# A change to a kernel

A Trainium2 kernel in raw Bass for eight cores. Each change is traced through the code before it is run; then its result is given, and at the end why.

## The inputs

From the reference program:

~~~python
D_MODEL = 1024
BATCH = 1
SEQ = 512
DEPTH = 1
RMS_EPS = 1e-6
N_MOD = 6
POOL_WINDOWS = (2, 4, 8, 16)
POOL_WIDTH = D_MODEL // 2
POOL_GROUP = POOL_WIDTH // len(POOL_WINDOWS)
MLA_HEADS = 8
QK_NOPE = D_MODEL // 16
QK_ROPE = D_MODEL // 32
V_HEAD = D_MODEL // 16
Q_LORA = D_MODEL // 4
KV_LORA = D_MODEL // 8
ROPE_THETA = 10000.0
Q_BLOCK = 128
MLA_WIDTH = MLA_HEADS * V_HEAD
IN_WIDTH = POOL_WIDTH + Q_LORA + KV_LORA + QK_ROPE + 2 * D_MODEL
PEER_HEADS = 8
PEER_KEYS = 128
PEER_EXPERTS = PEER_KEYS * PEER_KEYS
PEER_QUERY = 256
PEER_TOPK = 16
PEER_CHUNK = 128
kernel_name = "hybrid_pool_mla_peer_block"
_drawn_inputs = setup_inputs
def setup_inputs(seed: int = 0) -> dict:
    key = jax.random.key(seed)
    ks = jax.random.split(key, 24)
    L, D = DEPTH, D_MODEL
    def nrm(k, shape, scale):
        return jax.random.normal(k, shape, jnp.float32) * scale
    def gain(k, shape):
        return 1.0 + nrm(k, shape, 0.01)
    return {
        "x": nrm(ks[0], (BATCH, SEQ, D), 1.0),
        "c": nrm(ks[1], (BATCH, D), 1.0),
        "w_ada": nrm(ks[2], (L, D, N_MOD * D), 0.5 * D ** -0.5),
        "b_ada": nrm(ks[3], (L, N_MOD * D), 0.01),
        "g_pre1": gain(ks[4], (L, D)),
        "g_post1": gain(ks[5], (L, D)),
        "w_in": nrm(ks[6], (L, D, IN_WIDTH), D ** -0.5),
        "w_pool_group": nrm(ks[7], (L, len(POOL_WINDOWS), POOL_GROUP, POOL_GROUP), POOL_GROUP ** -0.5),
        "pool_scale": 1.0 + nrm(ks[8], (L, POOL_WIDTH), 0.1),
        "w_pool_o": nrm(ks[9], (L, POOL_WIDTH, D), POOL_WIDTH ** -0.5),
        "g_q_lat": gain(ks[10], (L, Q_LORA)),
        "w_q_up": nrm(ks[11], (L, Q_LORA, MLA_HEADS * (QK_NOPE + QK_ROPE)), Q_LORA ** -0.5),
        "g_kv_lat": gain(ks[12], (L, KV_LORA)),
        "w_kv_up": nrm(ks[13], (L, KV_LORA, MLA_HEADS * (QK_NOPE + V_HEAD)), KV_LORA ** -0.5),
        "w_mla_o": nrm(ks[14], (L, MLA_WIDTH, D), MLA_WIDTH ** -0.5),
        "w_out": nrm(ks[15], (L, D, D), D ** -0.5),
        "g_pre2": gain(ks[16], (L, D)),
        "g_post2": gain(ks[17], (L, D)),
        "w_query": nrm(ks[18], (L, D, PEER_HEADS * PEER_QUERY), D ** -0.5),
        "sub_keys1": nrm(ks[19], (L, PEER_HEADS, PEER_KEYS, PEER_QUERY // 2), (PEER_QUERY // 2) ** -0.5),
        "sub_keys2": nrm(ks[20], (L, PEER_HEADS, PEER_KEYS, PEER_QUERY // 2), (PEER_QUERY // 2) ** -0.5),
        "expert_u": nrm(ks[21], (L, PEER_EXPERTS, D), D ** -0.5),
        "expert_v": nrm(ks[22], (L, PEER_EXPERTS, D), 0.1),
    }
def setup_inputs(seed=0):
    import zlib
    import numpy as np
    out = dict(_drawn_inputs(seed))
    spreads = {}
    factors = {'g_pre1': 3.284, 'g_post1': 3.279, 'g_q_lat': 8.0, 'g_kv_lat': 6.67, 'g_post2': 8.0}
    for name, (base, spread) in spreads.items():
        noise = np.random.default_rng([zlib.crc32(name.encode()), seed]).standard_normal(out[name].shape)
        drawn = base * np.exp(spread * noise) if base else spread * noise
        out[name] = __import__('jax').numpy.asarray(drawn.astype(out[name].dtype))
    for name, factor in factors.items():
        out[name] = (out[name] * factor).astype(out[name].dtype)
    return out
~~~

## The kernel

This version passes the check below. Parts that the changes do not touch are left out, as marked.

~~~python
from contextlib import ExitStack
import concourse.bass as bass
from concourse import mybir
F32 = mybir.dt.float32
U32 = mybir.dt.uint32
ALU = mybir.AluOpType
ACT = mybir.ActivationFunctionType
AX_X = mybir.AxisListType.X
CORES = 8
P = 128
SEQ, D = 512, 1024
TOK = SEQ // CORES
ND = D // P
HALF = 512
POOL_G = 4
PAST = 16
WIN = PAST + TOK
Q_LORA, KV_LORA, ROPE = 256, 128, 32
KVR = KV_LORA + ROPE
LATW = KVR + Q_LORA
HEADS, NOPE, VH = 8, 64, 64
QK = NOPE + ROPE
PAIRS = HEADS // 2
KCH = SEQ // P
SM_SCALE = float(QK) ** -0.5
EPS = 1e-6
RH, TOPK, KEYS = 8, 16, 128
RPAIRS = RH // 2
SLOTS = RPAIRS * TOPK
NEG = -3.0e38
KH = 2
W_POOL = 0
W_GATE = W_POOL + KH
W_PO = W_GATE + 2 * 2 * KH
W_MO = W_PO + 2
W_OUT = W_MO + 2
W_QUERY = W_OUT + 2 * KH
N_W = W_QUERY + RPAIRS * KH
RING = 8
SHIFT1, SCALE1, GATE1, SHIFT2, SCALE2, GATE2 = range(6)
CHUNKS = [(SCALE1, 0), (SHIFT1, 0), (SCALE1, 1), (SHIFT1, 1)]
CHUNKS += [(vec, half) for vec in (GATE1, SHIFT2, SCALE2, GATE2) for half in range(2)]
N_A = KH * len(CHUNKS)
A_ROWS = KH * 4
A_LAST = N_A - 2 * KH
STREAM = [("A", i) for i in range(A_ROWS)] + [("W", 0), ("W", 1)]
X_AFTER = (("A", 3), ("A", 5))
TABLES_AFTER = ("A", A_ROWS - 1)
STREAM += [("A", i) for i in range(A_ROWS, A_ROWS + 4)] + [("W", i) for i in range(W_GATE, W_GATE + 4)]
for _i in range(4, 8, 2):
    STREAM += [("A", A_ROWS + _i + _j) for _j in range(2)] + [("W", W_GATE + _i + _j) for _j in range(2)]
STREAM += [("W", i) for i in range(W_PO, W_QUERY)]
STREAM += [("A", i) for i in range(A_ROWS + W_PO - W_GATE, A_LAST)]
STREAM += [("W", i) for i in range(W_QUERY, N_W)]
STREAM += [("A", i) for i in range(A_LAST, N_A)]
PLACE = {block: j for j, block in enumerate(STREAM)}
assert len(PLACE) == N_W + N_A
GAINS = (GATE1, SCALE2, GATE2)
ROWS_BANK = (4, 5, 4, 6)
GAIN_BANK = (7, None, 5, 1)
Q_AT = 192
NB = 8
TAB = {}
TABW = 0
for _name, _n in (("wq", 2 * HEADS * P), ("rope_k", 2 * KCH * ROPE), ("wgr", POOL_G * P), ("wv", HEADS * VH),
                  ("band", POOL_G * TOK), ("gkv", KV_LORA), ("rope_q", TOK), ("psc", POOL_G), ("gq", 2), ("place", 1)):
    TAB[_name] = slice(TABW, TABW + _n)
    TABW += _n
KEEPW = 2 * P + TOPK
ROWW = SEQ + 3 * D
LATE_ADA = (6, 9, 12, 15)
assert len(LATE_ADA) == N_A - A_LAST
NWD = 4
def build(nc, xa_in, xw_in, x_rows, cg_in, b_ada, wstream, lat_w, tab_in, k_upT, keep_in, row_in, keys, expert_uv, out):
    base = (nc.sbuf_base + 31) // 32 * 32
    ctx = ExitStack()
    with ctx:
        def sem(name):
            return ctx.enter_context(nc.semaphore(name))
        def at(name, kb, shape, dt=F32):
            return nc.alloc_sbuf_tensor_at(name, shape, dt, offset=base + int(kb * 1024))
        bank = [ctx.enter_context(nc.psum_tensor(f"bank{i}", [P, HALF], F32)) for i in range(8)]
# ... lines 83 to 109 left out
        kvbias = at("kvbias", 83, [P, KVR])
        xpool = at("xpool", 84, [WIN, HALF])
        mx = at("mx", 86, [P, POOL_G, TOK])
        ypT = at("ypT", 87, [P, POOL_G, TOK])
# ... lines 114 to 116 left out
        rq = at("rq", 90, [P, TOK])
        shift_bc = at("shift_bc", 90.5, [P, ND, P])
        sqw = at("sqw", 96.5, [P, ND, WIN])
        rtmp = at("rtmp", 96.5, [P, 2, KCH, ROPE])
        sqk = at("sqk", 97.5, [P, KV_LORA])
        rxw = at("rxw", 99, [P, WIN])
        csm = at("csm", 100.5, [P, 3, ND])
        mcol = at("mcol", 100.59375, [P, 2, ND])
        nmax = at("nmax", 100.71875, [P, PAIRS])
        rsum = at("rsum", 100.75, [P, PAIRS])
        rinv = at("rinv", 100.78125, [P, PAIRS])
        rrow = at("rrow", 100.8125, [P, KCH])
        kss = at("kss", 100.84375, [P, KCH])
        stat = at("stat", 100.875, [P, 8])
        eps = at("eps", 100.90625, [P, 1])
        SSZ, SSH, SSY, SPARE = 0, 1, 2, 3
        ring = at("ring", 101, [P, RING, 4, HALF])
        mod = at("mod", 165, [P, 6, D])
        sg = at("sg", 165, [P, 2, HALF])
        rows = at("rows", 189, [1, ROWW])
        token = rows[:, 0:SEQ]
        gains = rows[:, SEQ:ROWW].rearrange("p (i n) -> p i n", i=3)
        h = at("h", 203, [P, HALF])
        ones = at("ones", 205, [P, P])
        keep = at("keep", 205.5, [P, KEEPW])
        ident = keep[:, 0:P]
        fold = keep[:, P:2 * P]
        iota = keep[:, 2 * P:KEEPW]
        raw = at("raw", 0, [P, NB, 2, D])
        key_sb = at("key_sb", 64, [P, 2 * RH, KEYS])
        wd = at("wd", 72, [P, NWD, TOK])
        actv = at("actv", 73, [P, SLOTS])
        gel = at("gel", 73.25, [P, SLOTS])
        wg = at("wg", 73.5, [P, SLOTS])
        top_v = at("top_v", 73.75, [P, 2, TOPK])
        top_i = at("top_i", 73.875, [P, 2, TOPK], U32)
        top_if = at("top_if", 74, [P, 2, TOPK])
        best_v = at("best_v", 74.125, [P, TOPK])
        best_c = at("best_c", 74.1875, [P, TOPK], U32)
        best_ab = at("best_ab", 74.25, [P, 2, TOPK], U32)
        best_abf = at("best_abf", 74.375, [P, 2, TOPK])
        picks = at("picks", 74.5, [P, 2, TOPK])
        gexp = at("gexp", 74.625, [P, 2, TOPK])
        gsum = at("gsum", 74.75, [P, 2])
        gate = at("gate", 74.8125, [P, 2, TOPK])
        eidx = at("eidx", 75, [P, RPAIRS, TOPK], U32)
        last_idx = at("last_idx", 75.5, [P, 2], U32)
        junk = at("junk", 76, [P, HALF])
        xn2 = at("xn2", 78, [P, HALF])
        xn2d = at("xn2d", 80, [P, 2, HALF])
        mT = at("mT", 84, [P, 4, 2, TOK])
        xn2T = at("xn2T", 86, [P, 4, 2, TOK])
        sc = at("sc", 90.5, [P, RPAIRS, 2, KEYS])
        qT = at("qT", 94.5, [P, 2, 2, TOK])
        sc2 = at("sc2", 95.5, [P, 2, KEYS])
        cand = at("cand", 96.5, [P, 2, TOPK, TOPK])
        qrow = at("qrow", 98.5, [P, 2 * KEYS])
        cand2 = at("cand2", 99.5, [P, TOPK * TOPK])
        s_c = sem("c_loaded")
        s_xw = sem("x_window_loaded")
        s_x = [sem(f"x_loaded{i}") for i in range(2)]
        s_bias = sem("bias_loaded")
# ... lines 179 to 247 left out
        s_mT = sem("mT_ready")
        s_sq = sem("row_squares_summed")
        s_ss = sem("row_squares_folded")
        s_h1 = sem("h_updated")
        s_xn2 = sem("x2_normed")
        s_xtr = sem("x2_transposed")
        s_xT = sem("x2T_ready")
        s_dupp = sem("x2_doubled_psum")
        s_dup = sem("x2_doubled")
        s_qrow = sem("query_rows")
        s_qtr = sem("query_transposed")
        s_qT = sem("query_ready")
        s_scr = sem("scores_psum")
        s_sc = sem("scores_ready")
        s_eidx = sem("experts_picked")
        s_bv = sem("picks_shifted")
        s_ge = sem("picks_exp")
        s_gate = sem("gates_ready")
        s_last_v = sem("last_v_gathered")
        s_got = [sem(f"expert_gathered{i}") for i in range(NB)]
        s_dot = sem("expert_dot")
        s_gelu = sem("expert_gelu")
        s_wg = sem("expert_gated")
        s_wd = sem("expert_weight")
        s_y = sem("expert_added")
        s_fin = sem("out_ready")
        s_out = [sem(f"out_stored{i}") for i in range(2)]
        s_chain = sem("dve_chain")
        halves = [slice(c * HALF, (c + 1) * HALF) for c in range(2)]
        tiles = [slice(e * TOK, (e + 1) * TOK) for e in range(2)]
        block = ctx.enter_context(nc.Block())
        def ring_ready(kind, b):
            j = PLACE[kind, b]
            return s_ring[j % RING], 16 * (j // RING + 1)
        def ring_slot(kind, b):
            return PLACE[kind, b] % RING
        def multiplied(b):
            return s_wused, b + 1
        @block.sync
        def _(sp):
            for j, (kind, b) in enumerate(STREAM):
                if j >= RING:
                    k0, b0 = STREAM[j - RING]
                    sp.wait_ge(s_ada if k0 == "A" else s_wused, b0 + 1)
                sp.dma_start(ring[:, j % RING, :, :], wstream[j].rearrange("p (k n) -> p k n", k=4)
                             ).then_inc(s_ring[j % RING], 16)
                if j == 0:
                    sp.dma_start(xw[:], xw_in).then_inc(s_xw, 16)
                if (kind, b) in X_AFTER:
                    i = X_AFTER.index((kind, b))
                    k = slice(4 * i, 4 * i + 4)
                    sp.dma_start(xa[:, k, :], xa_in[:, k, :]).then_inc(s_x[i], 16)
                    sp.dma_start(latw[:, k, :], lat_w[:, k, :]).then_inc(s_lat_w[i], 16)
                if (kind, b) == TABLES_AFTER:
                    sp.dma_start(tab[:], tab_in).then_inc(s_tab, 16)
                    sp.dma_start(wkT[:], k_upT).then_inc(s_wk, 16)
                    sp.dma_start(keep[:], keep_in).then_inc(s_keep, 16)
                    sp.dma_start(rows[:], row_in).then_inc(s_rows, 16)
                if (kind, b) == ("A", A_ROWS + 5):
                    sp.dma_start(h[:], x_rows).then_inc(s_row, 16)
                if (kind, b) == ("A", A_LAST - 1):
                    sp.wait_ge(s_ctxp, 1)
                    sp.dma_start(key_sb[:], keys).then_inc(s_keys, 16)
            sp.wait_ge(s_fin, 1)
            sp.dma_start(out[:, 0:HALF // 2], h[:, 0:HALF // 2]).then_inc(s_out[0], 16)
            sp.wait_ge(s_out[0], 16)
            sp.wait_ge(s_out[1], 16)
        @block.gpsimd
        def _(pool):
            nc.gpsimd.memset(mod[:, 0:2, :], 0.0).then_inc(s_init, 1)
            nc.gpsimd.memset(ones[:], 1.0).then_inc(s_init, 1)
            nc.gpsimd.memset(mod[:, 2:6, :], 0.0).then_inc(s_init, 1)
            nc.gpsimd.memset(eps[:], EPS).then_inc(s_init, 1)
            for half in range(2):
                for k in range(4 * half, 4 * half + 4):
                    if k == 0:
                        continue
                    pool.wait_ge(s_sqx, k + 1)
                    if k >= 2:
                        pool.wait_ge(s_sqs, k - 1)
                    nc.gpsimd.tensor_tensor(sqx[:, 0, :], sqx[:, 0, :], sqx[:, k, :], ALU.add).then_inc(s_sqs, 1)
                pool.wait_ge(s_modc, 2 * half + 2)
                for k in range(4 * half, 4 * half + 4):
                    nc.gpsimd.tensor_copy(shift_bc[:, k, :], mcol[:, 1, k:k + 1].to_broadcast([P, P])).then_inc(s_sbc, 1)
            for n in range(SLOTS):
                p, k = divmod(n, TOPK)
                if k == 0:
                    pool.wait_ge(s_eidx, p + 1)
                if n >= NB:
                    pool.wait_ge(s_y, n - NB + 1)
                if n < SLOTS - 1:
                    index = bass.IndirectOffsetOnAxis(ap=eidx[:, p, k:k + 1], axis=0)
                    nc.gpsimd.indirect_dma_start(raw[:, n % NB].rearrange("p a d -> p (a d)"), None, expert_uv, index
                                                 ).then_inc(s_got[n % NB], 16)
                    continue
                pool.wait_ge(s_eidx, RPAIRS + 1)
                for i, loaded in enumerate((s_got[n % NB], s_last_v)):
                    index = bass.IndirectOffsetOnAxis(ap=last_idx[:, i:i + 1], axis=0)
                    nc.gpsimd.indirect_dma_start(raw[:, n % NB, i, :], None,
                                                 expert_uv.rearrange("e (i d) -> (e i) d", i=2), index).then_inc(loaded, 16)
        @block.scalar
        def _(act):
            a = nc.scalar
            a.dma_start(csm[:, 0:2, :], cg_in).then_inc(s_c, 16)
            act.wait_ge(s_init, 1)
            a.dma_start(mod[0:1, 0:2, :], b_ada[0:2, :].unsqueeze(0)).then_inc(s_bias, 16)
            act.wait_ge(s_c, 16)
            a.activation(csm[:, 2, :], csm[:, 0, :], ACT.Sigmoid).then_inc(s_sig_c, 1)
            act.wait_ge(s_init, 3)
            a.dma_start(mod[0:1, 2:6, :], b_ada[2:6, :].unsqueeze(0)).then_inc(s_bias_rows, 16)
            act.wait_ge(s_xw, 16)
            a.activation(sqw[:], xw[:], ACT.Square).then_inc(s_sqw, 1)
            act.wait_ge(s_var, 1)
            a.activation(rxw[:], rxw[:], ACT.Sqrt).then_inc(s_std, 1)
            for kh in range(KH):
                act.wait_ge(s_x[kh], 16)
                for k in range(4 * kh, 4 * kh + 4):
                    a.activation(sqx[:, k, :], xa[:, k, :], ACT.Square).then_inc(s_sqx, 1)
                act.wait_ge(s_modc, 2 * kh + 1)
                for k in range(4 * kh, 4 * kh + 4):
# ... lines 368 to 373 left out
            act.wait_ge(s_qraw, 1)
            a.activation(sqq[:], qlT[:], ACT.Square).then_inc(s_qsq, 1)
            for i in range(KCH):
                act.wait_ge(s_lat, i + 1)
                if i:
                    act.wait_ge(s_kss, i)
                a.activation(sqk[:], lat[:, i, 0:KV_LORA], ACT.Square, accum_out=kss[:, i:i + 1]).then_inc(s_kss, 1)
            act.wait_ge(s_var, 3)
            a.activation(kss[:], kss[:], ACT.Sqrt).then_inc(s_std, 1)
# ... lines 383 to 412 left out
            a.activation(mT[:], bank[1][:].rearrange("p (k e t) -> p k e t", k=4, e=2), ACT.Copy).then_inc(s_mT, 1)
            def squares(rows, col):
                a.activation(junk[:], rows, ACT.Square, accum_out=stat[:, col:col + 1]).then_inc(s_sq, 1)
            def sqrt_table():
                a.activation(stat[:, SPARE:SPARE + 1], eps[:], ACT.Sqrt)
            def root(col, n):
                act.wait_ge(s_ss, n)
                a.activation(stat[:, col:col + 1], bank[7][:, 0:1], ACT.Sqrt, bias=eps[:], scale=1.0 / D
                             ).then_inc(s_std, 1)
# ... lines 422 to 426 left out
            act.wait_ge(s_h1, 1)
            act.wait_ge(s_sq, 1)
            squares(h[:], SSH)
            root(SSH, 2)
# ... lines 431 to 445 left out
            def picks_exp(p):
                act.wait_ge(s_bv, p + 1)
                a.activation(gexp[:, 1, :], gexp[:, 0, :], ACT.Exp).then_inc(s_ge, 1)
            query(0)
            for e in range(2):
                act.wait_ge(s_dupp, e + 1)
                a.activation(xn2d[:, e, :], bank[6 if e == 0 else 1][:], ACT.Copy).then_inc(s_dup, 1)
            query(1)
            picks_exp(0)
            query(2)
            query(3)
            for n in range(SLOTS):
                p, k = divmod(n, TOPK)
                col = slice(n, n + 1)
                act.wait_ge(s_dot, n + 1)
                a.activation(gel[:, col], actv[:, col], ACT.Gelu_apprx_tanh).then_inc(s_gelu, 1)
                act.wait_ge(s_gelu, n + 1)
                if k == 0:
                    act.wait_ge(s_gate, p + 1)
                a.activation(wg[:, col], gate[:, p % 2, k:k + 1], ACT.Copy, scale=gel[:, col]).then_inc(s_wg, 1)
                act.wait_ge(s_wg, n + 1)
                if n >= NWD:
                    act.wait_ge(s_y, n - NWD + 1)
                a.activation(wd[:, n % NWD, :], fold[:, 0:TOK], ACT.Copy, scale=wg[:, col]).then_inc(s_wd, 1)
                if k == 3 and p + 1 < RPAIRS:
                    picks_exp(p + 1)
            sqrt_table()
            act.wait_ge(s_y, SLOTS)
            act.wait_ge(s_sq, 2)
            squares(bank[0][:], SSY)
            root(SSY, 3)
            act.wait_ge(s_fin, 2)
            a.dma_start(out[:, HALF // 2:], h[:, HALF // 2:]).then_inc(s_out[1], 16)
        @block.vector
        def _(dve):
            v = nc.vector
            count = [0]
            def link(ins):
                count[0] += 1
                ins.then_inc(s_chain, 1)
                dve.wait_ge(s_chain, count[0])
            def scaled(o, rows, r, g):
                return v.scalar_tensor_tensor(o, rows, r, g, ALU.mult, ALU.mult)
            def mean(o, sums, n):
                v.tensor_scalar(o, sums, 1.0 / n, EPS, ALU.mult, ALU.add).then_inc(s_var, 1)
            def ada_block(i):
                q, kh = divmod(i, KH)
                vec, half = CHUNKS[q]
                m = mod[:, vec, halves[half]]
                dve.wait_ge(*ring_ready("A", i))
                for k in range(4):
                    last = v.scalar_tensor_tensor(m, ring[:, ring_slot("A", i), k, :],
                                                  csm[:, 2, 4 * kh + k:4 * kh + k + 1], m, ALU.mult, ALU.add)
                    if k < 3:
                        link(last)
                last.then_inc(s_ada, 1)
                dve.wait_ge(s_ada, i + 1)
            def ada_columns(q):
                dve.wait_ge(s_adc, q + 1)
                vec, half = CHUNKS[q]
                cols = slice(4 * half, 4 * half + 4)
                if vec == SCALE1:
                    v.scalar_tensor_tensor(mcol[:, 0, cols], bank[7][:, 0:4], 1.0, csm[:, 1, cols], ALU.add, ALU.mult
                                           ).then_inc(s_modc, 1)
                else:
                    v.tensor_copy(mcol[:, 1, cols], bank[7][:, 0:4]).then_inc(s_modc, 1)
            def ada_rows(vec):
                n = (GATE1, SHIFT2, SCALE2, GATE2).index(vec)
                dve.wait_ge(s_adp, n + 1)
                m, s = mod[:, vec, 0:HALF], bank[ROWS_BANK[n]][:]
                if vec == SHIFT2:
                    last = v.tensor_copy(m, s)
                else:
                    link(v.tensor_copy(m, bank[GAIN_BANK[n]][:]))
                    last = v.scalar_tensor_tensor(m, s, 1.0 if vec == SCALE2 else 0.0, m, ALU.add, ALU.mult)
                last.then_inc(s_mod, 1)
# ... lines 522 to 534 left out
            def normed(k):
                v.tensor_scalar(xw[:, k, :], xw[:, k, :], mcol[:, 0, k:k + 1], mcol[:, 1, k:k + 1],
                                ALU.mult, ALU.add).then_inc(s_xn, 1)
            for half in range(2):
                if half:
# ... lines 540 to 557 left out
            for i in range(KCH):
                dve.wait_ge(s_kvp, i + 1)
                v.scalar_tensor_tensor(lat[:, i, :], bank[2 + i][:, 0:KVR], rrow[:, i:i + 1], kvbias[:],
                                       ALU.mult, ALU.add).then_inc(s_lat, 1)
            dve.wait_ge(s_tab, 16)
            dve.wait_ge(s_qsum, 1)
# ... lines 564 to 566 left out
            HR = ROPE // 2
# ... lines 568 to 581 left out
            four = [t.unsqueeze(2).to_broadcast([P, KCH, 4, ROPE]) for t in (rtmp[:, 0], rtmp[:, 1])]
            v.tensor_tensor(kr4[:], four[0], four[1], ALU.add).then_inc(s_kr4, 1)
            dve.wait_ge(s_bias_rows, 16)
            ada_block(8)
            dve.wait_ge(s_qup, 1)
            rot = [NOPE, P]
            v.scalar_tensor_tensor(qh[rot[0]:rot[1]], bank[4][rot[0]:rot[1], :].rearrange("p (h t) -> p h t", h=HEADS),
                                   SM_SCALE, rope_q_sb[rot[0]:rot[1], :].unsqueeze(1).to_broadcast([P - NOPE, HEADS, TOK]),
                                   ALU.mult, ALU.mult).then_inc(s_qrot, 1)
            dve.wait_ge(s_krtr, 1)
            v.tensor_copy(krT[NOPE:P, :], bank[3][NOPE:P, :]).then_inc(s_krT, 1)
# ... lines 593 to 597 left out
            for p in range(PAIRS):
                dve.wait_ge(s_att, p + 1)
                link(v.tensor_tensor(bank[2 + p][:], bank[2 + p][:], mask[:], ALU.add))
                v.tensor_reduce(nmax[:, p:p + 1], bank[2 + p][:], AX_X, ALU.max, negate=True).then_inc(s_max, 1)
            for p in range(PAIRS):
                dve.wait_ge(s_exp, p + 1)
                link(v.reciprocal(rinv[:, p:p + 1], rsum[:, p:p + 1]))
                v.tensor_scalar(pr[:, p, :], pr[:, p, :], rinv[:, p:p + 1], None, ALU.mult).then_inc(s_pn, 1)
            for p in (1, 3):
                dve.wait_ge(s_ptr, p + 1)
# ... lines 608 to 618 left out
            dve.wait_ge(s_sg, 2)
            v.tensor_tensor(sg[:, 0, :], bank[2][:], sg[:, 0, :], ALU.mult).then_inc(s_ma, 1)
            dve.wait_ge(*multiplied(W_MO + 1))
            link(v.tensor_tensor(sg[:, 1, :], bank[3][:], sg[:, 1, :], ALU.mult))
            dve.wait_ge(s_ma, 1)
            v.tensor_tensor(sg[:, 0, :], sg[:, 0, :], sg[:, 1, :], ALU.add).then_inc(s_mg, 1)
            ada_rows(SHIFT2)
            dve.wait_ge(s_mod, 2)
            def rstd_rows(col, n):
                r = stat[:, col:col + 1]
                dve.wait_ge(s_std, n)
                link(v.reciprocal(r, r))
                return r
            link(scaled(xn2[:], bank[2][:], rstd_rows(SSZ, 5), mod[:, GATE1, 0:HALF]))
            dve.wait_ge(s_row, 16)
            v.tensor_tensor(h[:], h[:], xn2[:], ALU.add).then_inc(s_h1, 1)
            for i in range(16, A_LAST):
                ada_block(i)
# ... lines 637 to 639 left out
            link(scaled(xn2[:], h[:], rstd_rows(SSH, 6), mod[:, SCALE2, 0:HALF]))
            v.tensor_tensor(xn2[:], xn2[:], mod[:, SHIFT2, 0:HALF], ALU.add).then_inc(s_xn2, 1)
            def top16(pieces):
                for vals, idx, src, rest in pieces:
# ... lines 644 to 655 left out
            def spread(t, dim):
                return t.unsqueeze(dim).to_broadcast([P, TOPK, TOPK])
            def spread2(t, dim):
                return t.unsqueeze(dim).to_broadcast([P, 2, TOPK, TOPK])
            def route(p):
                dve.wait_ge(s_sc, p + 1)
                top16([(top_v[:, s, :], top_i[:, s, :], sc[:, p, s, :], sc2[:, s, :]) for s in range(2)])
                v.tensor_copy(top_if[:], top_i[:])
                sums = cand[:, 0, :, :]
                link(v.tensor_tensor(sums, spread(top_v[:, 0, :], 2), spread(top_v[:, 1, :], 1), ALU.add))
                top16([(best_v, best_c, sums.rearrange("p a b -> p (a b)"), cand2[:])])
                if p:
                    dve.wait_ge(s_ge, p)
                v.tensor_tensor(gexp[:, 0, :], best_v[:], best_v[:, 0:1].to_broadcast([P, TOPK]), ALU.subtract
                                ).then_inc(s_bv, 1)
                v.tensor_scalar(best_ab[:, 0, :], best_c[:], 4, None, ALU.logical_shift_right)
                link(v.tensor_scalar(best_ab[:, 1, :], best_c[:], TOPK - 1, None, ALU.bitwise_and))
                link(v.tensor_copy(best_abf[:], best_ab[:]))
                for s in range(2):
                    last = v.tensor_tensor(cand[:, s], spread(best_abf[:, s, :], 2), spread(iota, 1), ALU.is_equal)
                link(last)
                for s in range(2):
                    last = v.tensor_tensor(cand[:, s], cand[:, s], spread(top_if[:, s, :], 1), ALU.mult)
                link(last)
                link(v.tensor_reduce(picks[:].rearrange("p s k -> p (s k)"), cand[:].rearrange("p s k a -> p (s k) a"),
                                     AX_X, ALU.add))
                v.scalar_tensor_tensor(eidx[:, p, :], picks[:, 0, :], float(KEYS), picks[:, 1, :], ALU.mult, ALU.add
                                       ).then_inc(s_eidx, 1)
                if p == RPAIRS - 1:
                    dve.wait_ge(s_eidx, RPAIRS)
                    last_pick = eidx[:, p, TOPK - 1:TOPK]
                    v.tensor_scalar(last_idx[:, 0:1], last_pick, 2.0, None, ALU.mult)
                    v.tensor_scalar(last_idx[:, 1:2], last_pick, 2.0, 1.0, ALU.mult, ALU.add).then_inc(s_eidx, 1)
            def gates(p):
                dve.wait_ge(s_ge, p + 1)
                link(v.tensor_reduce(gsum[:, 0:1], gexp[:, 1, :], AX_X, ALU.add))
                link(v.reciprocal(gsum[:, 1:2], gsum[:, 0:1]))
                if p >= 2:
                    dve.wait_ge(s_wg, TOPK * (p - 1))
                v.tensor_scalar(gate[:, p % 2, :], gexp[:, 1, :], gsum[:, 1:2], None, ALU.mult).then_inc(s_gate, 1)
            route(0)
            gates(0)
            dve.wait_ge(s_dup, 2)
            for n in range(SLOTS):
                p, k = divmod(n, TOPK)
                dve.wait_ge(s_got[n % NB], 16 * (n // NB + 1))
                v.scalar_tensor_tensor(raw[:, n % NB, 0, :], raw[:, n % NB, 0, :], 1.0,
                                       xn2d[:].rearrange("p e n -> p (e n)"), ALU.mult, ALU.mult,
                                       accum_out=actv[:, n:n + 1]).then_inc(s_dot, 1)
                if n in LATE_ADA:
                    ada_block(A_LAST + LATE_ADA.index(n))
                if n == LATE_ADA[-1] + 4:
                    ada_rows(GATE2)
                if k == 2 and p + 1 < RPAIRS:
                    route(p + 1)
                if k == 5 and p + 1 < RPAIRS:
                    gates(p + 1)
            dve.wait_ge(s_mod, 4)
            dve.wait_ge(s_sq, 3)
            v.tensor_tensor(xn2[:], bank[0][:], mod[:, GATE2, 0:HALF], ALU.mult)
            r = rstd_rows(SSY, 7)
            for i in range(2):
                cols = slice(i * HALF // 2, (i + 1) * HALF // 2)
                v.scalar_tensor_tensor(h[:, cols], xn2[:, cols], r, h[:, cols], ALU.mult, ALU.add).then_inc(s_fin, 1)
        @block.tensor
        def _(pe):
            def matmul(o, l, r, first, last):
                return nc.tensor.matmul(o, l, r, start=bool(first), stop=bool(last))
            def weights(b):
                pe.wait_ge(*ring_ready("W", b))
                return ring[:, ring_slot("W", b), :, :]
            pe.wait_ge(s_init, 2)
            pe.wait_ge(s_sqw, 1)
            for k in range(ND):
                last = matmul(bank[1][:, 0:WIN], ones[:], sqw[:, k, :], k == 0, k == ND - 1)
            last.then_inc(s_wss, 1)
            def ada_sum_columns(q):
                pe.wait_ge(s_ada, KH * (q + 1))
                if q:
                    pe.wait_ge(s_modc, q)
                vec, half = CHUNKS[q]
                for k in range(4):
                    col = half * HALF + k * P
                    last = matmul(bank[7][:, k:k + 1], mod[:, vec, col:col + P], ones[:, 0:1], True, True)
                last.then_inc(s_adc, 1)
            def ada_sum_rows(n):
                vec = (GATE1, SHIFT2, SCALE2, GATE2)[n]
                pe.wait_ge(s_ada, A_ROWS + 4 * (n + 1))
                if GAIN_BANK[n]:
                    pe.wait_ge(s_rows, 16)
                    for e in range(2):
                        matmul(bank[GAIN_BANK[n]][tiles[e], :], ones[0:1, 0:TOK], gains[:, GAINS.index(vec), halves[e]],
                               True, True)
                for e in range(2):
                    last = matmul(bank[ROWS_BANK[n]][tiles[e], :], ones[:, 0:TOK], mod[:, vec, halves[e]], True, True)
                last.then_inc(s_adp, 1)
            def beside(o, l, r, clears, last):
                return nc.tensor.matmul(o, l, r, start=bool(clears), stop=bool(last), skip_group_check=True)
            def latents(k):
                pe.wait_ge(s_xs, k + 1)
                for i in range(KCH):
                    last = beside(bank[2 + i][:, 0:KVR], xa[:, k, i * P:(i + 1) * P], latw[:, k, 0:KVR], k == 0, k == ND - 1)
                    if k == ND - 1:
                        last.then_inc(s_kvp, 1)
            def q_latents(k):
                pe.wait_ge(s_xn, k + 1)
                for i in range(2):
                    last = beside(bank[2 + i][:, Q_AT:Q_AT + TOK], latw[:, k, KVR + i * P:KVR + (i + 1) * P],
                                  xw[:, k, PAST:WIN], False, k == ND - 1)
                if k == ND - 1:
                    last.then_inc(s_qp, 1)
            def kv_bias(k):
                pe.wait_ge(s_sbc, k + 1)
                last = matmul(bank[1][:, 0:KVR], shift_bc[:, k, :], latw[:, k, 0:KVR], k == 0, k == ND - 1)
                if k == ND - 1:
                    last.then_inc(s_kvb, 1)
# ... lines 772 to 790 left out
            def packed(lhsT, b, o, k0, first, final):
                w = [weights(b), weights(b + 1)]
                for j in range(4):
                    for e in range(2):
                        last = matmul(o[tiles[e], :], lhsT(k0 + j), w[e][:, j, :], first and j == 0, final and j == 3)
                        if j == 3:
                            last.then_inc(s_wused, 1)
            def gate_half(g, kh):
                if kh == 0:
                    pe.wait_ge(*((s_var, 2) if g == 0 else (s_kvbias, 1)))
                packed(lambda k: xw[:, k, PAST:WIN], W_GATE + 4 * g + 2 * kh, bank[g], 4 * kh, kh == 0, kh == 1)
            pe.wait_ge(s_modc, 4)
# ... lines 803 to 806 left out
            def pool_half(kh):
                w = weights(W_POOL + kh)
                for j in range(4):
                    last = matmul(bank[6][0:WIN, :], xw[:, 4 * kh + j, :], w[:, j, :], kh + j == 0, kh and j == 3)
                last.then_inc(s_wused, 1)
# ... lines 812 to 834 left out
            pe.wait_ge(s_var, 4)
            matmul(bank[7][:], ones[0:1, :], token, True, True).then_inc(s_keypos, 1)
            def score_rope(p, first, final):
                return matmul(bank[2 + p][:], qh[NOPE:P, 2 * p:2 * p + 2, :], krT[NOPE:P, :], first, final)
            def score_latent(p, first, final):
                return matmul(bank[2 + p][:], qa[:, 2 * p:2 * p + 2, :], kvT[:], first, final)
# ... lines 841 to 846 left out
            for p in range(3):
                score_latent(p, False, True).then_inc(s_att, 1)
            score_rope(3, True, False)
            score_latent(3, False, True).then_inc(s_att, 1)
            gate_half(0, 0)
            for p in range(PAIRS):
# ... lines 853 to 883 left out
            def turn(rows, o, n, signal):
                for k in range(n):
                    last = nc.tensor.transpose(o[:, k * P:(k + 1) * P], rows[:, k * P:(k + 1) * P], ident)
                last.then_inc(signal, 1)
# ... lines 888 to 890 left out
            for kh in range(KH):
                packed(lambda k: mT[:, k % 4, k // 4, :], W_OUT + 2 * kh, bank[2], 4 * kh, kh == 0, kh == 1)
            def fold_squares(col, n):
                pe.wait_ge(s_sq, n)
                matmul(bank[7][:, 0:1], fold, stat[:, col:col + 1], True, True).then_inc(s_ss, 1)
            fold_squares(SSZ, 1)
            fold_squares(SSH, 2)
            pe.wait_ge(s_mod, 2)
            ada_sum_rows(2)
            pe.wait_ge(s_xn2, 1)
            turn(xn2[:], bank[3], 4, s_xtr)
            for e in range(2):
                matmul(bank[6 if e == 0 else 1][:], fold[tiles[e], :], xn2[tiles[e], :], True, True).then_inc(s_dupp, 1)
            pe.wait_ge(s_xT, 1)
            for p in range(RPAIRS):
                if p >= 2:
                    pe.wait_ge(s_qrow, p - 1)
                for kh in range(KH):
                    w = weights(W_QUERY + KH * p + kh)
                    for j in range(4):
                        for e in range(2):
                            last = matmul(bank[2 + p % 2][tiles[e], 0:2 * KEYS], xn2T[:, j, kh, :],
                                          w[:, j, e * 2 * KEYS:(e + 1) * 2 * KEYS], kh + j == 0, kh and j == 3)
                    last.then_inc(s_wused, 1)
                pe.wait_ge(s_qrow, p + 1)
                if p:
                    pe.wait_ge(s_qT, p)
                else:
                    pe.wait_ge(s_mod, 3)
                turn(qrow, bank[4], 2, s_qtr)
                pe.wait_ge(s_qT, p + 1)
                if p:
                    pe.wait_ge(s_sc, p)
                else:
                    pe.wait_ge(s_keys, 16)
                for s in range(2):
                    for e in range(2):
                        last = matmul(bank[5][tiles[e], s * KEYS:(s + 1) * KEYS], qT[:, s, e, :],
                                      key_sb[:, s * RH + 2 * p + e, :], True, True)
                last.then_inc(s_scr, 1)
            def expert(n):
                pe.wait_ge(s_wd, n + 1)
                pe.wait_ge(*((s_last_v, 16) if n == SLOTS - 1 else (s_got[n % NB], 16 * (n // NB + 1))))
                for e in range(2):
                    last = matmul(bank[0][tiles[e], :], wd[:, n % NWD, :], raw[:, n % NB, 1, halves[e]],
                                  n == 0, n == SLOTS - 1)
                last.then_inc(s_y, 1)
            for n in range(SLOTS):
                expert(n)
                if n == LATE_ADA[-1] + 2:
                    ada_sum_rows(3)
            fold_squares(SSY, 3)
def kernel(**inputs):
    import numpy as np
    import concourse.bacc as bacc
    from concourse.bass_utils import run_bass_kernel_spmd
    a = {k: np.ascontiguousarray(v) for k, v in inputs.items()}
    f = np.float32
    def blocks(w):
        rows, cols = w.shape
        b = w.reshape(rows // HALF, 4, P, cols // HALF, HALF).transpose(3, 0, 2, 1, 4)
        return b.reshape(cols // HALF, rows // HALF, P, 4 * HALF)
    w_in = a["w_in"][0]
    KV0 = HALF + Q_LORA
    KR0 = KV0 + KV_LORA
    G0 = KR0 + ROPE
    def stream():
        ada = blocks(a["w_ada"][0])
        modulation = np.concatenate([ada[2 * vec + half] for vec, half in CHUNKS])
        gates = blocks(w_in[:, G0:])
        parts = [blocks(w_in[:, 0:HALF])[0]]
        for g in range(2):
            parts += list(gates[2 * g:2 * g + 2].transpose(1, 0, 2, 3))
        parts += list(blocks(a["w_pool_o"][0])) + list(blocks(a["w_mla_o"][0]))
        parts += list(blocks(a["w_out"][0]).transpose(1, 0, 2, 3)) + list(blocks(a["w_query"][0]))
        weights = np.concatenate(parts)
        return np.stack([(modulation if kind == "A" else weights)[i] for kind, i in STREAM])
    def swapped(w):
        return np.concatenate([w[..., ROPE // 2:], w[..., :ROPE // 2]], -1)
    def chunks(w):
        return w.reshape(-1, P, w.shape[-1]).transpose(1, 0, 2)
    lat_w = chunks(np.concatenate([w_in[:, KV0:G0], w_in[:, HALF:KV0]], -1))
    qu = a["w_q_up"][0].reshape(Q_LORA, HEADS, QK)
    q_up = np.concatenate([qu, swapped(qu[..., NOPE:])], -1).reshape(2, P, HEADS, P).transpose(1, 0, 2, 3)
    kvu = a["w_kv_up"][0].reshape(KV_LORA, HEADS, NOPE + VH)
    inv = f(1) / (f(10000.0) ** (np.arange(0, ROPE, 2, dtype=f) / f(ROPE)))
    ang = np.arange(SEQ, dtype=f)[:, None] * inv[None, :].astype(f)
    cos, sin = np.cos(ang).astype(f), np.sin(ang).astype(f)
    cos, sin = np.concatenate([cos, cos], 1), np.concatenate([-sin, sin], 1)
    def band(first):
        b = np.zeros((WIN, POOL_G, TOK), f)
        for g, w in enumerate((2, 4, 8, 16)):
            for t in range(TOK):
                n = min(first + t + 1, w)
                b[PAST + t - n + 1:PAST + t + 1, g, t] = f(1) / f(n)
                b[PAST + t, g, t] -= f(1)
        return b
# ... lines 988 to 990 left out
    fold = np.tile(np.eye(TOK, dtype=f), (2, 2))
# ... lines 992 to 1025 left out
    for core in range(CORES):
# ... lines 1027 to 1031 left out
    for name in order:
        v = in_maps[0][f"in_{name}"]
        args.append(nc.dram_tensor(f"in_{name}", v.shape, mybir.dt.from_np(v.dtype), kind="ExternalInput").ap())
    args.append(nc.dram_tensor("out_0", (P, HALF), F32, kind="ExternalOutput").ap())
# ... lines 1036 to 1040 left out
~~~

## The check

Each version is built for the chip and then run in the instruction-level simulator with its race detector on. The run must end, and the outputs must be finite and agree with the reference within bounds. A version can fail by a data race, a semaphore race, a deadlock, NaN or inf, wrong values, a read of memory that it has not written, or a refusal by the build. The simulator fills memory that was never written with NaN and refuses most reads of bytes that still belong to an earlier tile.

## Change 1, to the kernel above

~~~diff
--- before.py
+++ after.py
@@ -60,6 +60,10 @@
 GAIN_BANK = (7, None, 5, 1)
 Q_AT = 192
 NB = 8
+TAIL = 3
+FULL = SLOTS - TAIL
+LAST = SLOTS - 1
+QUARTER = HALF // 2
 TAB = {}
 TABW = 0
 for _name, _n in (("wq", 2 * HEADS * P), ("rope_k", 2 * KCH * ROPE), ("wgr", POOL_G * P), ("wv", HEADS * VH),
@@ -160,7 +164,8 @@
         gsum = at("gsum", 74.75, [P, 2])
         gate = at("gate", 74.8125, [P, 2, TOPK])
         eidx = at("eidx", 75, [P, RPAIRS, TOPK], U32)
-        last_idx = at("last_idx", 75.5, [P, 2], U32)
+        last_idx = at("last_idx", 75.5, [P, 2, TAIL], U32)
+        quarter_idx = at("quarter_idx", 75.53125, [P, 4], U32)
         junk = at("junk", 76, [P, HALF])
         xn2 = at("xn2", 78, [P, HALF])
         xn2d = at("xn2d", 80, [P, 2, HALF])
@@ -263,7 +268,9 @@
         s_bv = sem("picks_shifted")
         s_ge = sem("picks_exp")
         s_gate = sem("gates_ready")
-        s_last_v = sem("last_v_gathered")
+        s_last_u = [sem(f"last_u_gathered{i}") for i in range(TAIL)]
+        s_last_v = [sem(f"last_v_gathered{i}") for i in range(TAIL - 1)]
+        s_quarter = [sem(f"last_v_columns_gathered{i}") for i in range(2)]
         s_got = [sem(f"expert_gathered{i}") for i in range(NB)]
         s_dot = sem("expert_dot")
         s_gelu = sem("expert_gelu")
@@ -329,22 +336,33 @@
                 pool.wait_ge(s_modc, 2 * half + 2)
                 for k in range(4 * half, 4 * half + 4):
                     nc.gpsimd.tensor_copy(shift_bc[:, k, :], mcol[:, 1, k:k + 1].to_broadcast([P, P])).then_inc(s_sbc, 1)
-            for n in range(SLOTS):
+            for n in range(FULL):
                 p, k = divmod(n, TOPK)
                 if k == 0:
                     pool.wait_ge(s_eidx, p + 1)
                 if n >= NB:
                     pool.wait_ge(s_y, n - NB + 1)
-                if n < SLOTS - 1:
-                    index = bass.IndirectOffsetOnAxis(ap=eidx[:, p, k:k + 1], axis=0)
-                    nc.gpsimd.indirect_dma_start(raw[:, n % NB].rearrange("p a d -> p (a d)"), None, expert_uv, index
-                                                 ).then_inc(s_got[n % NB], 16)
-                    continue
-                pool.wait_ge(s_eidx, RPAIRS + 1)
-                for i, loaded in enumerate((s_got[n % NB], s_last_v)):
-                    index = bass.IndirectOffsetOnAxis(ap=last_idx[:, i:i + 1], axis=0)
-                    nc.gpsimd.indirect_dma_start(raw[:, n % NB, i, :], None,
-                                                 expert_uv.rearrange("e (i d) -> (e i) d", i=2), index).then_inc(loaded, 16)
+                index = bass.IndirectOffsetOnAxis(ap=eidx[:, p, k:k + 1], axis=0)
+                nc.gpsimd.indirect_dma_start(raw[:, n % NB].rearrange("p a d -> p (a d)"), None, expert_uv, index
+                                             ).then_inc(s_got[n % NB], 16)
+            pool.wait_ge(s_eidx, RPAIRS + 1)
+            uv_rows = expert_uv.rearrange("e (i d) -> (e i) d", i=2)
+            for t in range(TAIL):
+                n = FULL + t
+                pool.wait_ge(s_y, n - NB + 1)
+                index = bass.IndirectOffsetOnAxis(ap=last_idx[:, 0, t:t + 1], axis=0)
+                nc.gpsimd.indirect_dma_start(raw[:, n % NB, 0, :], None, uv_rows, index).then_inc(s_last_u[t], 16)
+            for t in range(TAIL - 1):
+                n = FULL + t
+                index = bass.IndirectOffsetOnAxis(ap=last_idx[:, 1, t:t + 1], axis=0)
+                nc.gpsimd.indirect_dma_start(raw[:, n % NB, 1, :], None, uv_rows, index).then_inc(s_last_v[t], 16)
+            quarter_rows = expert_uv.rearrange("e (i d) -> (e i) d", i=8)
+            for part in range(2):
+                for e in range(2):
+                    q = 2 * e + part
+                    index = bass.IndirectOffsetOnAxis(ap=quarter_idx[:, q:q + 1], axis=0)
+                    nc.gpsimd.indirect_dma_start(raw[:, LAST % NB, 1, q * QUARTER:(q + 1) * QUARTER], None, quarter_rows,
+                                                 index).then_inc(s_quarter[part], 16)
         @block.scalar
         def _(act):
             a = nc.scalar
@@ -683,9 +701,13 @@
                                        ).then_inc(s_eidx, 1)
                 if p == RPAIRS - 1:
                     dve.wait_ge(s_eidx, RPAIRS)
-                    last_pick = eidx[:, p, TOPK - 1:TOPK]
-                    v.tensor_scalar(last_idx[:, 0:1], last_pick, 2.0, None, ALU.mult)
-                    v.tensor_scalar(last_idx[:, 1:2], last_pick, 2.0, 1.0, ALU.mult, ALU.add).then_inc(s_eidx, 1)
+                    last_picks = eidx[:, p, TOPK - TAIL:TOPK]
+                    v.tensor_scalar(last_idx[:, 0, :], last_picks, 2.0, None, ALU.mult)
+                    v.tensor_scalar(last_idx[:, 1, :], last_picks, 2.0, 1.0, ALU.mult, ALU.add)
+                    for q in range(4):
+                        last = v.tensor_scalar(quarter_idx[:, q:q + 1], eidx[:, p, TOPK - 1:TOPK], 8.0, 4.0 + q,
+                                               ALU.mult, ALU.add)
+                    last.then_inc(s_eidx, 1)
             def gates(p):
                 dve.wait_ge(s_ge, p + 1)
                 link(v.tensor_reduce(gsum[:, 0:1], gexp[:, 1, :], AX_X, ALU.add))
@@ -698,7 +720,7 @@
             dve.wait_ge(s_dup, 2)
             for n in range(SLOTS):
                 p, k = divmod(n, TOPK)
-                dve.wait_ge(s_got[n % NB], 16 * (n // NB + 1))
+                dve.wait_ge(*((s_got[n % NB], 16 * (n // NB + 1)) if n < FULL else (s_last_u[n - FULL], 16)))
                 v.scalar_tensor_tensor(raw[:, n % NB, 0, :], raw[:, n % NB, 0, :], 1.0,
                                        xn2d[:].rearrange("p e n -> p (e n)"), ALU.mult, ALU.mult,
                                        accum_out=actv[:, n:n + 1]).then_inc(s_dot, 1)
@@ -930,15 +952,22 @@
                 last.then_inc(s_scr, 1)
             def expert(n):
                 pe.wait_ge(s_wd, n + 1)
-                pe.wait_ge(*((s_last_v, 16) if n == SLOTS - 1 else (s_got[n % NB], 16 * (n // NB + 1))))
+                pe.wait_ge(*((s_got[n % NB], 16 * (n // NB + 1)) if n < FULL else (s_last_v[n - FULL], 16)))
                 for e in range(2):
-                    last = matmul(bank[0][tiles[e], :], wd[:, n % NWD, :], raw[:, n % NB, 1, halves[e]],
-                                  n == 0, n == SLOTS - 1)
+                    last = beside(bank[0][tiles[e], :], wd[:, n % NWD, :], raw[:, n % NB, 1, halves[e]], n == 0, False)
                 last.then_inc(s_y, 1)
-            for n in range(SLOTS):
+            for n in range(LAST):
                 expert(n)
                 if n == LATE_ADA[-1] + 2:
                     ada_sum_rows(3)
+            pe.wait_ge(s_wd, SLOTS)
+            for part in range(2):
+                pe.wait_ge(s_quarter[part], 32)
+                for e in range(2):
+                    q = 2 * e + part
+                    last = beside(bank[0][tiles[e], part * QUARTER:(part + 1) * QUARTER], wd[:, LAST % NWD, :],
+                                  raw[:, LAST % NB, 1, q * QUARTER:(q + 1) * QUARTER], False, True)
+            last.then_inc(s_y, 1)
             fold_squares(SSY, 3)
 def kernel(**inputs):
     import numpy as np
~~~

### Trace

1. Hunks, in the diff's order.
- Constants: TAIL = 3, FULL = 61, LAST = 63, QUARTER = 256.
- SBUF: `last_idx` grows to [P, 2, 3] U32, and `quarter_idx` [P, 4] U32 is new at 75.53125 KiB.
- Semaphores: one `s_last_v` is replaced by three `s_last_u`, two `s_last_v` and two `s_quarter`.
- Pool: full-row gathers for n = 0..60, then three u gathers, two v gathers and four quarter gathers.
- DVE in `route(3)`: two index writes over three picks and four quarter index writes, with one increment on the last.
- DVE dot loop: the wait for n >= 61 moves to `s_last_u`.
- PE: `expert` uses `beside` with stop False, the loop runs to n = 62, and four 256-column matmuls finish bank 0.

2. Do the new index tiles overlap a live neighbour? `eidx` starts at byte 76800 and holds 4·16·4 = 256 bytes, ending at 77056. `last_idx` starts at 77312 and holds 24 bytes, ending at 77336. `quarter_idx` starts at 77344 and holds 16 bytes, ending at 77360. `junk` starts at 77824. All are disjoint and 4-byte aligned. Earlier-phase tensors at these addresses may be declared in left-out lines. The writes come in `route(3)`, in the middle of the expert stage. That is after `dve.wait_ge(s_sc, p + 1)`, whose scores depend on the whole first stage; the unseen declarations themselves are not judged.

3. Are the index values right? At n = 61 + t, p = 3 and k = 13 + t. `eidx[:, p, TOPK - TAIL:TOPK]` is columns 13..15, so t matches k. A row of `expert_uv` has 2048 floats, since a full gather fills `raw[:, n % NB]` of 2·1024. With i = 2, u is row 2e and v is row 2e + 1, as written.

With i = 8, d = 256 and u takes rows 8e..8e+3, while v quarter q is row 8e + 4 + q. The code writes `8.0, 4.0 + q`, which agrees. The largest value is 16383·8 + 7 = 131071, below 2^24, so the fp32 arithmetic is exact (the Trainium skill's VectorE page gives that bound).

4. Are the indices visible before Pool reads them? DVE waits `s_eidx, RPAIRS` (4) before reading `eidx`, which covers the same-engine read-after-write. The six index writes touch disjoint bytes and none reads another. Only the last carries the increment, to 5. Pool does `pool.wait_ge(s_eidx, RPAIRS + 1)`, that is 5, before any tail gather. The Trainium skill states that VectorE's queue is strict FIFO and that a next op starts only when the pipe empties, unless it is not held. All these outputs start in one quadrant, so could an earlier index write still be in flight when the sixth completes? They run through one in-order pipeline at one element each, or three for the first two, so the last is behind all of them. Five lightweight instructions of the same kind do not overtake in a FIFO.

5. Does Pool overwrite a slot still in use? The first tail trip is n = 61, slot 5, with `wait_ge(s_y, 54)`. Slot 5 last held n = 53, whose expert makes s_y 54. The DVE dot on n = 53 comes before its gelu, wg and wd, and so before that expert. n = 62 waits 55 for slot 6, and n = 63 waits 56 for slot 7. The v and quarter gathers have no waits of their own, but they follow these on Pool's in-order sequencer. By then s_y has reached 56, which covers slots 5, 6 and 7 entirely. The DVE dot writes `raw[:, n % NB, 0, :]`, while the later v gathers fill index 1, so those bytes do not meet.

6. Do consumers wait for the right loads?
- DVE at n = 60 waits `s_got[4]` for 16·8 = 128; slot 4 has n = 4, 12, ..., 60, eight loads.
- DVE at n = 61, 62, 63 waits `s_last_u[0..2]` at 16, one gather each.
- PE `expert(60)` waits `s_got[4]` at 128. `expert(61)` and `expert(62)` wait `s_last_v[0]` and `[1]`.
- `expert(63)` no longer exists, so index 2 of a two-element list is never reached.

7. Can `s_quarter` pass early? For each part, two gathers (e = 0, 1) add 16 each to `s_quarter[part]`. The DMA page warns that two in-flight DMAs sharing a semaphore can satisfy a partial threshold. Here the only wait is `s_quarter[part], 32`, the full total of both. Nothing else increments it, so 32 means that both landed.

8. Is there a cycle through the reordered gathers? v for n = 61 is issued after Pool's wait s_y >= 56. Experts 0..55 need only full-row gathers, all issued before n = 61 in Pool order. Expert 61 is the first to need the tail, and it comes after s_y reaches 61. ACT's `wait_ge(s_y, n - NWD + 1)` at n = 63 asks for 60, which experts 0..59 supply. The s_eidx 5 increment comes from `route(3)` at n = 34 of the DVE loop, which needs nothing later. No cycle appears.

9. Are the last matmuls right? For q = 2e + part, the destination is `raw[..., 1, q*256:(q+1)*256]`. The output is `bank[0][tiles[e], part*256 ...]`, and the old operand was `halves[e]`, columns 512e. Column 512e + 256·part equals 256q, so each output column keeps its operand. The weight is `wd[:, 63 % 4 = 3]`, guarded by `wait_ge(s_wd, SLOTS)`.

10. Does accumulation survive? Only n == 0 passes start, once per tile e: partitions 0..63 and 64..127, different quadrants. By the PSUM page, `first_mm` clears only the written quadrants, and later matmuls add where bits are set. After n = 0 all 512 columns have their bits set in all quadrants, so 256-column writes with start False add. The stop flag has no effect on hardware by the same page. The two parts together pass stop True over every column, and `skip_group_check=True` skips the group check for these matmuls. In between, `ada_sum_rows(3)` at n = 17 uses banks 6 and 1, so no other start touches bank 0.

11. Are the readers of bank 0 released correctly? s_y gets 63 increments from experts 0..62 and one from the fourth final matmul, making 64. ACT does `act.wait_ge(s_y, SLOTS)` before `squares(bank[0][:], SSY)`. Matmuls finish in program order by the TensorE page, so one increment on the last covers all four and no bank collision follows. DVE reads bank 0 after `s_sq, 3`, following ACT's read.

12. Are the new operands legal? Index APs are [P, 1] U32 as before, and gather outputs are [P, 1024] or [P, 256] with a contiguous last dim. The quarter rows are 1 KiB. Net six more semaphores are declared; the total is partly in left-out lines. Outstanding Pool DMAs rise to about fourteen of 128 rows each, small against a 16 KiB per partition descriptor carveout.

13. Weighing: nothing found leads to a fault. The riskiest new access is the quarter gathers into slot 7 without a wait of their own. It is closed by `pool.wait_ge(s_y, n - NB + 1)` at n = 63 earlier on the same queue, with `pe.wait_ge(s_quarter[part], 32)` on the reading side. The remaining doubt is the handling of the open group in bank 0. The forecast is that the version should pass.

Verdict before the run: it passes the check (chance of passing: 88 in 100).

### Result

The version passed the check. It also gave the right result on a Trainium2 chip.

## Why change 1 passed

A near version failed with a data race:

~~~text
PsumBankConflict: PSUM bank conflict (core 0): Activation READ(bank0) and the earlier PE WRITE(bank0) both use PSUM bank 0, partitions 0-31, and nothing orders them: the earlier instruction is PE instruction #478 and engine Activation is only synchronized with PE instructions through #477.
Prior Instruction I-2597 :  PE Matmult wait:S[last_v_columns_gathered1]>=32 out=[dt.float32@bank0_set+256:[[512, 64], [1, 256]]] in=[dt.float32@raw_95_set+15616:[[16384, 128], [1, 256]], dt.float32@wd_97_set+192:[[256, 128], [1, 64]]] start_tensor_calc=False stop_tensor_calc=True tile_size=(128, 64) tile_position=(0, 0) 
[cut]
~~~

From that version to this one (the hunks that bear on the fault; 2 others are left out):

~~~diff
--- before.py
+++ after.py
@@ -490,12 +489,7 @@
                     picks_exp(p + 1)
             sqrt_table()
+            act.wait_ge(s_y, SLOTS)
             act.wait_ge(s_sq, 2)
-            for part in range(2):
-                act.wait_ge(*((s_y_part, 1) if part == 0 else (s_y, SLOTS)))
-                cols = slice(part * QUARTER, (part + 1) * QUARTER)
-                if part:
-                    act.wait_ge(s_sq, 3)
-                a.activation(junk[:, cols], bank[0][:, cols], ACT.Square, accum_out=stat[:, SSY + part:SSY + part + 1]
-                             ).then_inc(s_sq, 1)
+            squares(bank[0][:], SSY)
             root(SSY, 3)
             act.wait_ge(s_fin, 2)
@@ -740,8 +734,6 @@
                     gates(p + 1)
             dve.wait_ge(s_mod, 4)
-            for part in range(2):
-                dve.wait_ge(s_sq, 3 + part)
-                cols = slice(part * QUARTER, (part + 1) * QUARTER)
-                v.tensor_tensor(xn2[:, cols], bank[0][:, cols], mod[:, GATE2, cols], ALU.mult)
+            dve.wait_ge(s_sq, 3)
+            v.tensor_tensor(xn2[:], bank[0][:], mod[:, GATE2, 0:HALF], ALU.mult)
             r = rstd_rows(SSY, 7)
             for i in range(2):
@@ -976,9 +968,6 @@
                     last = beside(bank[0][tiles[e], part * QUARTER:(part + 1) * QUARTER], wd[:, LAST % NWD, :],
                                   raw[:, LAST % NB, 1, q * QUARTER:(q + 1) * QUARTER], False, True)
-                last.then_inc(s_y_part if part == 0 else s_y, 1)
-            for part in range(2):
-                pe.wait_ge(s_sq, 3 + part)
-                last = matmul(bank[7][:, 0:1], fold, stat[:, SSY + part:SSY + part + 1], part == 0, part == 1)
-            last.then_inc(s_ss, 1)
+            last.then_inc(s_y, 1)
+            fold_squares(SSY, 3)
 def kernel(**inputs):
     import numpy as np
~~~

The likeliest break was bank 0's readers. The last expert's product now lands as four 256-column matmuls, two per `part`, and a reader released between parts would share the bank with PE. PE puts its only final increment after both parts, in `last.then_inc(s_y, 1)`. Experts 0..62 give 63 and this makes 64, so `act.wait_ge(s_y, SLOTS)` holds ACT until all four are done; DVE follows through `dve.wait_ge(s_sq, 3)`.

The near version used `s_y_part if part == 0 else s_y`, and ACT read `bank[0][:, cols]` of part 0 after `s_y_part`. The message sets an ACT read of bank 0 against PE #478; it must be the part 0 read, since the part 1 read waits for `s_y, SLOTS`, which comes after #478. Its output `bank0_set+256` and input offset 15616 = 7·2048 + 1024 + 256 identify it as part 1, e = 0. ACT was synchronized through #477, likely part 0's last matmul. Columns were disjoint, but the bank and partitions 0-31 were shared. The PSUM page says a different address in the same bank and quadrant still collides on trn2, and the message applies that rule. The near version's part 0 DVE read was likewise ordered only behind `s_sq` 3; the message does not name it.

The trace in hindsight. Step 11 decided it: one increment after all four matmuls, then ACT, then DVE. Step 13 ranked the quarter gathers as riskiest; the near run points rather to the bank 0 read that step 11 had closed. Step 4's claim that six small DVE writes complete in order is inference, step 12's descriptor figure is an estimate, and step 2 left unseen declarations open. The pass settles that the `skip_group_check=True` matmuls into bank 0 are accepted, the doubt left in step 13, and that the simulator found no overlap or race in these places. The correct chip result is an observation; it does not establish step 4's ordering in general.

To carry over. When a change splits a matmul's output columns into parts within one PSUM bank, check that every ACT or DVE reader of that bank either waits for the last part on those partitions or is itself waited for by PE before the next part, since disjoint columns do not separate accesses.
